# A change to a kernel

A Trainium2 kernel in raw Bass. Each change is traced through the code before it is run; then its result is given, and at the end why.

## The inputs

From the reference program:

~~~python
D_MODEL = 1024
BATCH = 1
SEQ = 1024
DEPTH = 1
N_MIXERS = 3
RMS_EPS = 1e-6
BLOCK = 128
NEG = -1e30
SWA_HEAD_DIM = 64
SWA_HEADS = D_MODEL // SWA_HEAD_DIM
SWA_KV_HEADS = SWA_HEADS // 8
SWA_GROUP = SWA_HEADS // SWA_KV_HEADS
WINDOW = 128
SB_HEAD_DIM = 64
SB_HEADS = D_MODEL // SB_HEAD_DIM
RET_QK_DIM = 256
RET_HEADS = D_MODEL // RET_QK_DIM
RET_V_DIM = 2 * RET_QK_DIM
D_FF = 4 * D_MODEL
N_A = len(range(0, DEPTH, N_MIXERS))
N_B = len(range(1, DEPTH, N_MIXERS))
N_C = len(range(2, DEPTH, N_MIXERS))
GRID_W = 64
CTX_LEN = 256
MLA_HEADS = 8
QK_NOPE = 64
QK_ROPE = 32
QK_DIM = QK_NOPE + QK_ROPE
V_DIM = 64
Q_LORA = 384
KV_LORA = 256
ROPE_THETA = 10000.0
Q_BLOCK = 128
F_GROUPS = 4
F_GROUP_DIM = 128
D_F = F_GROUPS * F_GROUP_DIM
OFF_Q = 0
OFF_KV = OFF_Q + Q_LORA
OFF_KPE = OFF_KV + KV_LORA
OFF_F = OFF_KPE + QK_ROPE
OFF_GA = OFF_F + D_F
OFF_GB = OFF_GA + D_MODEL
N_IN = OFF_GB + D_MODEL
N_EXPERTS = 16
D_EXPERT = 512
CAPACITY_FACTOR = 2
EPS = 1e-6
def setup_inputs(seed=0):
    out = dict(first_inputs(seed))
    for name, value in second_inputs(seed + 1).items():
        if name != "x":
            out[name + "_2"] = value
    return out
def setup_inputs(seed=0):
    import zlib
    import numpy as np
    out = dict(_drawn_inputs(seed))
    spreads = {}
    factors = {'attn_norm': 5.4,
     'mlp_norm': 3.021,
     'final_norm': 2.885,
     'swa_sinks': 2.858,
     'ctx_2': 8.0,
     'c_ctx_2': 8.0,
     'b_mod_2': 4.457,
     'norm1_g_2': 8.0,
     'q_a_norm_g_2': 8.0,
     'kv_a_norm_g_2': 8.0,
     'w_q_up_2': 4.603,
     'q_norm_g_2': 8.0,
     'k_norm_g_2': 8.0,
     'norm2_g_2': 8.0}
    for name, (base, spread) in spreads.items():
        noise = np.random.default_rng([zlib.crc32(name.encode()), seed]).standard_normal(out[name].shape)
        drawn = base * np.exp(spread * noise) if base else spread * noise
        out[name] = __import__('jax').numpy.asarray(drawn.astype(out[name].dtype))
    for name, factor in factors.items():
        out[name] = (out[name] * factor).astype(out[name].dtype)
    return out
~~~

## The kernel

This version passes the check below. Parts that the changes do not touch are left out, as marked.

~~~python
import itertools
from contextlib import ExitStack
import numpy as np
import concourse.bass as bass
from concourse import mybir
F32 = mybir.dt.float32
F32R = mybir.dt.float32r
U32 = mybir.dt.uint32
ALU = mybir.AluOpType
ACT = mybir.ActivationFunctionType
AX = mybir.AxisListType
P = 128
# ... lines 13 to 16 left out
KB = 1024
# ... lines 18 to 22 left out
O_X = O_HL + N_HL * 8 * KB
O_U = O_X + 32 * KB
O_V = O_U + 64 * KB
# ... lines 26 to 28 left out
        self.e, self.met = e, {}
    def wait_ge(self, sem, value):
        if self.met.get(id(sem), 0) < value:
            self.met[id(sem)] = value
            self.e.wait_ge(sem, value)
class Steps:
    def __init__(self, sem):
        self.sem, self.value, self.taken = sem, {}, 0
    def plan(self, *steps):
        for s in steps:
            assert s not in self.value, s
            self.value[s] = len(self.value) + 1
# ... lines 41 to 44 left out
    def one(self, *step):
        self.taken += 1
        assert self.value[step] == self.taken, (step, self.value[step], self.taken)
        return self.sem, 1
class Loads:
    def __init__(self, sem):
        self.sem = sem
    def at(self, n):
        return self.sem, 16 * n
class Stage:
    def __init__(self, sem, name, pool=True):
# ... lines 56 to 61 left out
def f(ap):
    return ap.bitcast(F32)
def mm3(e, o, l, r, first, last, skip=False):
    e.matmul(o, l[0], r[0], start=first, stop=False, skip_group_check=skip)
    e.matmul(o, l[0], r[1], start=False, stop=False, skip_group_check=skip)
    return e.matmul(o, l[1], r[0], start=False, stop=last, skip_group_check=skip)
def _program(nc, A, out, ctx):
    def sem(name):
        return ctx.enter_context(nc.semaphore(name))
    base = (nc.sbuf_base + 31) // 32 * 32
    ctx.enter_context(nc.sbuf_tensor("arena", [P, ARENA // 4], F32))
    psum = ctx.enter_context(nc.psum_tensor("psum", [P, 8, 512], F32))
    def at(name, shape, off, dt=F32):
        return nc.alloc_sbuf_tensor_at(name, [P] + list(shape), dt, offset=base + off)
    def pair(name, shape, off_hi, off_lo):
        return at(name + "_hi", shape, off_hi, F32R), at(name + "_lo", shape, off_lo, F32R)
    def bank(b, lo=0, hi=512):
        return psum[:, b, lo:hi]
# ... lines 80 to 102 left out
    consts, vec_in = Loads(sem("consts_in")), Loads(sem("vec_in"))
# ... lines 104 to 107 left out
    turn = [0]
    def next_banks(n=1, but=()):
        b = turn[0]
        while b + n > 8 or set(but) & set(range(b, b + n)):
            b = (b + 1) % 8
        turn[0] = (b + n) % 8
        return b
# ... lines 115 to 140 left out
    w_in = [Loads(sem(f"raw_in{i}")) for i in range(N_RAW + 23)]
# ... lines 142 to 173 left out
    def load_raw(sp, x):
# ... lines 175 to 178 left out
        sp.e.dma_start(x.buf(), A[x.name][x.i]).then_inc(w_in[x.slot].sem, 16)
# ... lines 180 to 214 left out
    def ch(t, k, c0=0, c1=1024):
        return t[0][:, k, c0:c1], t[1][:, k, c0:c1]
    class Norm:
# ... lines 218 to 242 left out
        def sums(self, pe):
            claim(pe, self.b_sum)
            last = (self.s.dve(self.name, "add", self.n - 1) if self.n > 1 else self.s.act(self.name, "sq", 0))
            pe.wait_ge(*last)
            for tb in range(self.nb):
                m = pe.e.matmul(psum[:, self.b_sum, tb:tb + 1], self.sq[0][:, tb * P:(tb + 1) * P], self.inv,
                                start=tb == 0, stop=tb == self.nb - 1, skip_group_check=True)
            m.then_inc(*self.s.pe.one(self.name, "sum"))
            hand_over(self.b_sum, 1, self.s.act(self.name, "sd"))
        def root(self, act, *marks):
            act.wait_ge(*self.s.pe(self.name, "sum"))
# ... lines 254 to 284 left out
    class NormH(Norm):
# ... lines 286 to 315 left out
        def sums(self, pe, i):
            claim(pe, self.b_sums[i])
            pe.wait_ge(*self.s.dve(self.name, "add", self.n - 1, i))
            for tb in range(4):
                m = pe.e.matmul(psum[:, self.b_sums[i], tb:tb + 1], self.sq[0][:, (4 * i + tb) * P:(4 * i + tb + 1) * P],
                                self.inv, start=tb == 0, stop=tb == 3, skip_group_check=True)
            m.then_inc(*self.s.pe.one(self.name, "sum", i))
            hand_over(self.b_sums[i], 1, self.s.act(self.name, "sd", i))
        def root(self, act, i):
            act.wait_ge(*self.s.pe(self.name, "sum", i))
# ... lines 326 to 340 left out
    class NormRow(NormH):
# ... lines 342 to 349 left out
        def sums(self, pe, i):
            claim(pe, self.b + i)
            pe.wait_ge(*self.s.dve(self.name, "add", self.n - 1, i))
            pe.e.matmul(bank(self.b + i), ones[:], self.sq[0][:, half(i)], start=True, stop=True).then_inc(
                *self.s.pe.one(self.name, "sum", i))
            hand_over(self.b + i, 1, self.s.act(self.name, "sd", i))
        def root(self, act, i):
            act.wait_ge(*self.s.pe(self.name, "sum", i))
# ... lines 358 to 364 left out
    x_in = [Loads(sem(f"x_in{i}")) for i in range(8)]
# ... lines 366 to 377 left out
    zeros = at("zeros", [512], O_V + 16 * KB, F32R)
# ... lines 379 to 395 left out
    def in_sp(sp):
        sp.e.dma_start(vec[:], A["vec"]).then_inc(vec_in.sem, 16)
        load_tile(sp, T_K)
        for k in range(8):
            sp.e.dma_start(X[:, k, :], A["xT"][:, k, :]).then_inc(x_in[k].sem, 16)
            if k == 0:
                load_tile(sp, T_V)
    def in_pool(pool):
        for dst, src in ((ident, "ident"), (ones, "ones"), (gq, "gq"), (gk, "gk"), (rope, "rope")):
            pool.e.dma_start(dst[:], A[src]).then_inc(consts.sem, 16)
# ... lines 406 to 425 left out
    def in_dve(dve):
        dve.e.memset(f(zeros[:]), 0.0).then_inc(*si.dve.one("zeros"))
# ... lines 428 to 455 left out
    def in_pe(pe):
        for b in kv_b:
            claim(pe, b)
        pe.wait_ge(*si.dve("zeros"))
# ... lines 460 to 497 left out
    bias_in = [Loads(sem(f"bias_in{i}")) for i in range(2)]
    spill_out = [Loads(sem(f"os_out{i}")) for i in range(2)]
    spill_in = [Loads(sem(f"os_in{i}")) for i in range(3)]
# ... lines 501 to 609 left out
    def swa_pool(pool):
        for z in range(2):
            pool.wait_ge(*si.pe("n1", "sum", 1))
            pool.e.dma_start(bS[z][:], A["bias"][z]).then_inc(bias_in[z].sem, 16)
        for j in range(-1, 6):
# ... lines 615 to 620 left out
            if j + 3 < 8:
                pool.wait_ge(*sw.dve("max", j + 1, 7, 1))
                pool.e.dma_start(bS[(j + 3) % 2][:], A["bias"][j + 3]).then_inc(bias_in[(j + 3) % 2].sem, 16)
# ... lines 624 to 630 left out
        for i in range(2):
            pool.wait_ge(*sw.pe("turn", 6, 7))
            pool.e.dma_start(X[:, 2 * i:2 * i + 2, :], A["xT"][:, 2 * i:2 * i + 2, :]).then_inc(xr_in[i].sem, 16)
# ... lines 634 to 636 left out
    def spill(pool, j, i):
        for x, o in enumerate((Ohi, Olo)):
            pool.e.dma_start(A["os"][x, j, :, half(i)].bitcast(F32R), o[:, half(i)]).then_inc(spill_out[i].sem, 16)
    def reload(pool, j):
        for x in range(2):
            pool.e.dma_start(O1[x][:, j, :], A["os"][x, j].bitcast(F32R)).then_inc(
# ... lines 643 to 728 left out
    def swa_dve(dve):
# ... lines 730 to 766 left out
        for j in range(-1, 9):
            for s in range(8):
# ... lines 769 to 823 left out
                if s == (1 if j == 7 else 0) and now:
                    dve.wait_ge(*(sw.act("exp", 7, 7, 1) if j == 7 else sw.act("sink", j)))
                    dve.e.tensor_tensor(sink_e, sink_e, ssum(j), ALU.add).then_inc(*sw.dve.one("sum", j))
                    dve.wait_ge(*sw.dve("sum", j))
# ... lines 828 to 953 left out
    mraw_in = [Loads(sem(f"mraw_in{i}")) for i in range(2)]
    dmraw_in = [Loads(sem(f"dmraw_in{i}")) for i in range(4)]
    srow_in, dsrow_in = Loads(sem("srow_in")), Loads(sem("dsrow_in"))
    xr_in = [Loads(sem(f"xr_in{i}")) for i in range(4)]
    x1r_out = [Loads(sem(f"x1r_out{i}")) for i in range(2)]
    ta_out = {i: Loads(sem(f"ta_out{i}")) for i in range(1, 8)}
# ... lines 960 to 964 left out
    turn[0] = 2
# ... lines 966 to 1144 left out
    def so_pool(pool):
        for i in range(2, 4):
            pool.wait_ge(*sw.pe("turn", 7, 7))
            pool.e.dma_start(X[:, 2 * i:2 * i + 2, :], A["xT"][:, 2 * i:2 * i + 2, :]).then_inc(xr_in[i].sem, 16)
        for n in range(8):
            if n > 1:
                pool.wait_ge(*x1r_out[n % 2].at(n // 2))
            for x in (half(0), half(1)) if n == 7 else (slice(0, 1024),):
                pool.wait_ge(*so.dve(n, 0 if x == half(0) else 1))
                pool.e.dma_start(A["x1r"][:, n, x], X[:, n, x]).then_inc(x1r_out[n % 2].sem, 16)
# ... lines 1155 to 1209 left out
    def copy_hi(act, i, k, x):
        act.wait_ge(*so.dve(f"sum{i}", k))
# ... lines 1212 to 1471 left out
    def up_pe(pe):
        for g in range(N_G):
            for i in THEN if g else FIRST:
# ... lines 1475 to 1480 left out
                for k in range(4):
                    if g == 0:
                        pe.wait_ge(*so.dve(f"lo{i}", k))
                    m = mm3(pe.e, bank(b), cols([x[:, half(h)] for x in w], k, 128), ch(B_OP[i], k, 0, 512),
                            k == 0 and i not in ONTO, k == 3, True)
                m.then_inc(*ml.pe.one("u", g, i))
                if (g, i) == (0, 1):
                    for y in range(2):
                        nm2.sums(pe, y)
# ... lines 1490 to 1500 left out
    def store(sp, g, i, buf, *marks):
# ... lines 1502 to 1505 left out
        sp.e.dma_start(A["ta"][i - 1, g // 2, :, half(g % 2)], buf[:]).then_inc(ta_out[i].sem, 16)
# ... lines 1507 to 1515 left out
    def up_sp(sp):
# ... lines 1517 to 1519 left out
        for g in range(N_G):
# ... lines 1521 to 1527 left out
            if g == 0:
                sp.wait_ge(*so.dve("lo4", 3))
                sp.e.dma_start(srow[:], A["c_b"]).then_inc(srow_in.sem, 16)
            if g < N_G - 1:
                for i in up_mods(g + 1):
                    if i > 33:
                        sp.wait_ge(*ml.dve("mod", 0, i - 2))
                    sp.e.dma_start(mraw[i % 2][:], A["w_mod"][i]).then_inc(mraw_in[i % 2].sem, 16)
# ... lines 1536 to 1555 left out
    def down_pool(pool):
        pool.wait_ge(*ml.pe("u", N_G - 1, 4))
        for i in range(2):
            pool.e.dma_start(dsrow[i][:], A[("c_b", "cc_b")[i]]).then_inc(dsrow_in.sem, 16)
# ... lines 1560 to 1562 left out
        for s in range(M_TO):
            if s in x_at:
                i = x_at[s]
                pool.wait_ge(*lo_mark(T_S[s]))
                pool.e.dma_start(X[:, 2 * i:2 * i + 2, :], A["x1r"][:, 2 * i:2 * i + 2, :]).then_inc(xr_in[i].sem, 16)
            for r in down_rows(s):
                if r > 3:
                    pool.wait_ge(*ml.dve("mod", *row_jobs(r - 4)[-1]))
                pool.e.dma_start(dmraw[r % 4][:], A["w_mod"][D_ROWS[r]]).then_inc(dmraw_in[r % 4].sem, 16)
# ... lines 1572 to 1635 left out
                e.tensor_tensor(buf(h, 0), buf(h, 0), buf(h, j), ALU.add).then_inc(*ml.dve.one(name, "add", h, j))
# ... lines 1637 to 1671 left out
    def down_pe(pe):
        def step(s, d, c2):
# ... lines 1674 to 1677 left out
            for h in range(2):
                m = mm3(pe.e, bank(b), cols([y[:, half(h)] for y in w], d, 128), [y[:, half(h)] for y in x],
# ... lines 1680 to 1698 left out
    CSH1, CSC1 = mod[:, 48:56], mod[:, 56:64]
    SCF = modb[:, 0:8]
    x1_out = [Loads(sem(f"x1_out{i}")) for i in range(4)]
    r1_out = Loads(sem("r1_out"))
    fn = Stage(sem, "final_norm", pool=False)
    g_b = [2, 4, 6, 0]
# ... lines 1705 to 1707 left out
    fn.pe.plan(("sums", 1), ("row", 1), ("sums", 0), ("row", 0))
# ... lines 1709 to 1723 left out
    def final_sums(pe, i):
# ... lines 1725 to 1730 left out
        m.then_inc(*fn.pe.one("sums", i))
# ... lines 1732 to 1738 left out
    def project(pe, gs, i, ks=range(8)):
        ws = [use(pe, T_F[g]) for g in gs]
        for k in ks:
            pe.wait_ge(*u_mark(k, i))
            for g, w in zip(gs, ws):
                if k == 0:
                    claim(pe, g_b[g] + i)
                m = mm3(pe.e, bank(g_b[g] + i), cols(w, k, 128), ch(U, k, 512 * i, 512 * i + 512), k == 0, k == 7)
# ... lines 1747 to 1755 left out
    def final_root(act, i):
        c = slice(4 * i, 4 * i + 4)
        act.wait_ge(*fn.pe("sums", i))
# ... lines 1759 to 1826 left out
        dve.e.reciprocal(r1, s1).then_inc(*fn.dve.one("r1"))
    ff = [at(f"ff{i}", [1024], O_V + 4 * i * KB) for i in range(2)]
    FF = [pair(f"FF{i}", [1024], O_V + (16 + 8 * i) * KB, O_V + (20 + 8 * i) * KB) for i in range(2)]
# ... lines 1830 to 1838 stand in the diff
    f2nd = at("f2nd", [512], O_V + 56 * KB)
    gx, ex, nE, y512 = small[:, 96:108], small[:, 108:117], small[:, 117:120], small[:, 120:123]
    FA = pair("FA", [2, 512], O_X, O_X + 4 * KB)
    FB = pair("FB", [2, 512], O_X + 8 * KB, O_X + 12 * KB)
    M64 = at("M64", [512], O_X + 16 * KB, F32R)
    W64 = at("W64", [1024], O_X + 18 * KB, F32R)
    B_E, B_E64, B_64 = g_b[1] + 1, g_b[3] + 1, g_b[3]
    cd_in, w64_in = Loads(sem("cd_in")), Loads(sem("w64_in"))
    fo = Stage(sem, "fourier", pool=False)
    fo.act.plan(("cd",))
    fo.dve.plan(("cd",), ("zero", 0), ("zero", 1), ("z64",))
    fo.pe.plan(("f", 0), ("f", 1), ("f", 2), ("chan", 0), ("chan", 1), ("f", 3), ("e", 0), ("pos", 0), ("chan", 2),
               ("chan", 3), ("e", 1), ("e", 2), ("pos", 1), ("pos", 2))
    T_F = [tile("w_f", g, fo.pe("f", g)) for g in range(4)]
# ... lines 1853 to 1855 left out
    def four_pool(pool):
        for k in (4, 5, 6, 7, 0, 1, 2, 3):
            for h in range(2):
                pool.wait_ge(*x2_mark(k, h))
            pool.e.dma_start(A["x1s"][:, k, :], X[:, k, :]).then_inc(x1_out[k // 2].sem, 16)
        pool.wait_ge(*fn.pe("sums", 0))
# ... lines 1862 to 1867 stand in the diff
                    ("e", 2), ("a", 1), ("b", 1), ("a", 2)):
        fo.act.plan((what, g), *([("alt", g, 0), ("alt", g, 1)] if what == "hi" else []))
    for what, g in (("fold", 0), ("fold", 1), ("lo", 0), ("lo", 1), ("z", 0), ("fold", 2), ("z", 1), ("lo", 2),
                    ("fold", 3), ("lo", 3), ("z", 2), ("z", 3), ("a", 0), ("b", 0), ("w64", 0), ("a", 1), ("b", 1),
                    ("a", 2)):
        if what == "fold":
            fo.dve.plan(("fe", g), ("fo", g), ("fold", g))
        else:
# ... lines 1876 to 1886 stand in the diff
            return slice(0, P), bank(g_b[2 * i]), FA[0][:, i, :]
        return slice(0, 96), bank(B_64), M64[:]
    def four_act(act):
        def second(g):
# ... lines 1891 to 1893 left out
            act.e.activation(f2nd[:], bank(g_b[g] + 1), ACT.Copy).then_inc(*fo.act.one("second", g))
        def hi(g):
# ... lines 1896 to 1899 left out
            for s in range(2):
                if g:
                    act.wait_ge(*fo.act("alt", g - 1, s))
                act.e.activation(alt[s][:], ff[g % 2][:, s:256:2], ACT.Copy, scale=(1.0, -1.0)[s],
                                 accum_out=gx[:, 3 * g + 1 + s:3 * g + 2 + s]).then_inc(*fo.act.one("alt", g, s))
        def edge(i):
            act.wait_ge(*fo.pe("e", 2 if i else 0))
            b, c, r = (B_E, 0, P) if i == 0 else (B_E64, 0, P) if i == 1 else (B_E64, 4, 96)
# ... lines 1908 to 1925 left out
            act.e.activation(d[r, 0:256:2], a[r, 0:256:2], ACT.Identity, bias=ex[r, 3 * i:3 * i + 1])
            act.e.activation(d[r, 1:256:2], a[r, 1:256:2], ACT.Identity, bias=nE[r, i:i + 1])
            act.e.activation(d[r, 256:512], a[r, 256:512], ACT.Copy).then_inc(*fo.act.one("a", i))
# ... lines 1929 to 1935 stand in the diff
        hi(0)
        hi(1)
        second(2)
# ... lines 1939 to 1948 left out
        act.wait_ge(*w64_in.at(1))
# ... lines 1950 to 1953 left out
        sines(0)
# ... lines 1955 to 1958 left out
        sines(1)
# ... lines 1960 to 1972 left out
    def four_dve(dve):
        e = dve.e
        def fold(g):
            x, a, b = ff[g % 2], bank(g_b[g]), f2nd
# ... lines 1977 to 1985 left out
            e.tensor_tensor(fo_[:, 1:512], a[:, 1:512], b[:, 511:0:-1], ALU.subtract).then_inc(*fo.dve.one("fo", g))
            dve.wait_ge(*fo.dve("fe", g))
            e.tensor_copy(gx[:, 3 * g:3 * g + 1], fe[:, 256:257])
# ... lines 1989 to 2014 left out
        def sines_lo(i):
            dve.wait_ge(*fo.act("b", i))
            e.tensor_tensor(FB[1][:, i, :], bank(g_b[2 * i] + 1), f(FB[0][:, i, :]), ALU.subtract).then_inc(
# ... lines 2018 to 2024 stand in the diff
        e.memset(f(Z64[0][:]), 0.0)
        e.memset(f(Z64[1][:]), 0.0).then_inc(*fo.dve.one("z64"))
        fold(0)
# ... lines 2028 to 2051 left out
    def four_pe(pe):
        def over_channels(g):
            x = FF[g % 2]
            pe.wait_ge(*fo.dve("fold", g))
# ... lines 2056 to 2063 stand in the diff
            b, c, r = (B_E, 0, P) if i == 0 else (B_E64, 0, P) if i == 1 else (B_E64, 4, 96)
# ... lines 2065 to 2072 stand in the diff
            ws = [use(pe, t) for t in T_DFT]
            pe.wait_ge(*fo.dve("z", 2 * i + 1))
            for n in range(8):
                b, c, o = g_b[2 * i] + n // 4, 256 * (n % 4), 256 * (n % 4 // 2)
                m = mm3(pe.e, bank(b, o, o + 256), [y[:, n * P:n * P + P] for y in Z[i]],
                        [y[:, c:c + 256] for y in ws[n // 4]], n % 2 == 0, n % 2 == 1)
            m.then_inc(*fo.pe.one("pos", i))
            hand_over(g_b[2 * i], 1, fo.dve("a", i))
            hand_over(g_b[2 * i] + 1, 1, fo.dve("b", i))
        def middle_rows():
            w = use(pe, T_DFT[0])
            for n in range(4):
                o = 256 * (n // 2)
                m = mm3(pe.e, psum[0:96, B_64, o:o + 256], [y[:, n, :] for y in Z64],
# ... lines 2087 to 2098 left out
        hand_over(g_b[1], 1, fo.dve("z", 1))
        over_channels(2)
        over_channels(3)
        gate_b(pe, 0, 0)
# ... lines 2103 to 2105 left out
        hand_over(B_E64, 1, fo.act("e", 2))
        over_positions(1)
        middle_rows()
        gate_b(pe, 0, 1)
    cT = at("cT", [8, 256], O_V + 8 * KB)
    HC = at("HC_hi", [8, 256], O_V, F32R)
    HCl = [at(f"HC_lo{i}", [4, 256], O_V + (28 + 28 * i) * KB, F32R) for i in range(2)]
    csq = [at(f"csq{i}", [256], O_V + (32 + i) * KB) for i in range(2)]
    ctmp = [at(f"ctmp{i}", [256], O_V + (34 + i) * KB) for i in range(2)]
# ... lines 2115 to 2117 left out
    ctx_in = Loads(sem("ctx_in"))
    ts_out = [Loads(sem(f"ts_out{i}")) for i in range(2)]
    gb = Stage(sem, "gate_b", pool=False)
    gmraw = [at(f"gmraw{i}", [512], O_V + (16 + 2 * i) * KB) for i in range(4)]
    gsrow = at("gsrow", [1024], O_V + 24 * KB)
    gmraw_in = [Loads(sem(f"gmraw_in{i}")) for i in range(4)]
    gsrow_in = Loads(sem("gsrow_in"))
    wsum = [at(f"wsum{i}", [512], O_X + (22 + 2 * i) * KB) for i in range(2)]
    sines = [at(f"sines{i}", [512], O_X + (26 + 2 * i) * KB) for i in range(2)]
    gb_b, fo_b = {}, {}
    T_GB, T_FO = [], []
# ... lines 2129 to 2151 stand in the diff
            gb.dve.plan(("wsum", j + 2))
# ... lines 2153 to 2163 stand in the diff
        T_FO.append(tile("w_fo", j, gb.pe("fo", j), 512))
        tiles[T_FO[j]].folded = wsum[j % 2][:], gb.dve("wsum", j)
    gb.dve.plan(*[("mod", 92 + i) for i in range(4)], *[("late", i) for i in range(3)])
    def hc(k):
        return HC[:, k, :], HCl[k // 4][:, k % 4, :]
    def gates_b_pool(pool):
        pool.wait_ge(*fo.pe("pos", 2))
        pool.wait_ge(*fo.dve("w64", 0))
        pool.e.dma_start(cT[:], A["ctxT"]).then_inc(ctx_in.sem, 16)
        pool.e.dma_start(gsrow[:], A["c_b"]).then_inc(gsrow_in.sem, 16)
        gate_mods_in(pool, 0)
        for j in range(8):
            pool.wait_ge(*gb.dve("ts", j))
            pool.e.dma_start(A["ts"][j], tsb[j % 2][:]).then_inc(ts_out[j % 2].sem, 16)
            if j:
                gate_mods_in(pool, j)
    def gate_mods_in(pool, j):
        for i in range(4):
            if j:
                pool.wait_ge(*gb.dve("mod", 60 + 4 * j + i))
            pool.e.dma_start(gmraw[i][:], A["w_mod"][64 + 4 * j + i]).then_inc(gmraw_in[i].sem, 16)
# ... lines 2185 to 2200 left out
    def gates_b_act(act):
        for j in range(8):
            if j == 1:
                act.wait_ge(*gsrow_in.at(1))
                act.e.activation(gsrow[:], gsrow[:], ACT.Silu).then_inc(*gb.act.one("silu"))
                for k in range(8):
                    nc_.square(act, k, cT[:, k, :], ctx_in.at(1))
            make_hi(act, T_GB[j] + 3)
            for i in range(2):
# ... lines 2210 to 2212 left out
                act.e.activation(gbs[j % 2][:, half(i)], bank(gb_b[j, i]), ACT.Sigmoid).then_inc(
                    *gb.act.one("gb", j, i))
            act.wait_ge(*gb.pe("sines", j))
            if j > 1:
                act.wait_ge(*gb.dve("fo", j - 2))
            act.e.activation(sines[j % 2][:], bank(fo_b[j, 1]), ACT.Copy).then_inc(*gb.act.one("sines", j))
# ... lines 2219 to 2229 stand in the diff
        dve.wait_ge(*gb.act("sines", j))
        if j > 1:
            dve.wait_ge(*ts_out[j % 2].at(j // 2))
# ... lines 2233 to 2236 left out
        dve.e.tensor_copy(t[:, 512:513], psum[:, B_512, j:j + 1]).then_inc(*gb.dve.one("fo", j))
# ... lines 2238 to 2240 left out
    def gates_b_dve(dve):
        for j in range(8):
            if j == 1:
                for k in range(1, 8):
                    nc_.add(dve, k)
            make_lo(dve, T_FO[j] + 3)
            merge_four(dve, j)
            if j < 6:
# ... lines 2249 to 2264 stand in the diff
        late_modulation(dve)
    def gate_b(pe, j, i):
        w, b = use(pe, T_GB[j]), gb_b[j, i]
        claim(pe, b)
        for k in range(8):
            m = mm3(pe.e, bank(b), cols(w, k, 128), ch(U, k, 512 * i, 512 * i + 512), k == 0, k == 7)
        m.then_inc(*gb.pe.one("gb", j, i))
        hand_over(b, 1, gb.act("gb", j, i))
    def fourier_out(pe, j):
        w, (a, b) = use(pe, T_FO[j]), (fo_b[j, 0], fo_b[j, 1])
        claim(pe, b)
        pe.wait_ge(*fo.dve("b", 1))
        for i in range(2):
            m = mm3(pe.e, bank(b), cols(w, 2 + i, 128), ch(FB, i, 0, 512), i == 0, i == 1)
        m.then_inc(*gb.pe.one("sines", j))
        hand_over(b, 1, gb.act("sines", j))
        claim(pe, a)
        pe.wait_ge(*fo.dve("a", 1))
        for i in range(2):
            mm3(pe.e, bank(a), cols(w, i, 128), ch(FA, i, 0, 512), i == 0, False)
# ... lines 2285 to 2287 left out
        if j == 0:
            claim(pe, B_512)
        else:
            pe.wait_ge(*gb.dve("fo", j - 1))
        to = psum[:, B_512, j:j + 1]
        for i in range(2):
            pe.e.matmul(to, wsum[j % 2][:, i * P:i * P + P], y512[:, i:i + 1], start=i == 0, stop=False)
        pe.e.matmul(to, f(W64[0:64, j * P:j * P + P]), y512[0:64, 2:3], start=False, stop=True).then_inc(
            *gb.pe.one("fo", j))
# ... lines 2297 to 2310 stand in the diff
    ck = pair("ck", [2, TA], O_V + 8 * KB, O_V + 18 * KB)
    qs = [at(f"qs{i}", [1024], O_X + 4 * i * KB) for i in range(2)]
    ks = [at(f"ks{i}", [TA], O_X + (8 + 5 * i) * KB) for i in range(2)]
# ... lines 2314 to 2317 left out
    ga_out = [Loads(sem(f"ga_out{i}")) for i in range(2)]
# ... lines 2319 to 2322 left out
    for k in range(3):
        for i in range(2):
            la_b["q", k, i] = next_banks()
# ... lines 2326 to 2331 left out
    for k in range(2):
        for i in range(3):
            la_b["k", k, i] = next_banks()
# ... lines 2335 to 2339 left out
    sum_b = next_banks()
    for i in range(3):
        kp_b[i] = next_banks()
        if i == 2:
            la.pe.plan(("sums",))
# ... lines 2345 to 2348 left out
    kt_b = next_banks(2)
# ... lines 2350 to 2353 left out
    def plan_ga(j):
        for i in range(2):
            ga_b[j, i] = 3 + i if j > 4 else next_banks()
# ... lines 2357 to 2359 left out
    def ga_act(act, j, between=None):
# ... lines 2361 to 2370 left out
        act.e.dma_start(A["gas"][j], gas[s][:]).then_inc(ga_out[s].sem, 16)
    def ga_pe(pe, j, between=None):
        w = use(pe, T_GA[j])
        for i in range(2):
            b = ga_b[j, i]
            claim(pe, b)
            for k in range(8):
                m = mm3(pe.e, bank(b), cols(w, k, 128), ch(U, k, 512 * i, 512 * i + 512), k == 0, k == 7)
# ... lines 2379 to 2382 left out
    def latent_pe(pe):
        for k in range(3):
            w = use(pe, T_QA[k])
            for i in range(2):
                b = la_b["q", k, i]
                claim(pe, b)
                for kc in range(8):
                    m = mm3(pe.e, bank(b), cols(w, kc, 128), ch(U, kc, 512 * i, 512 * i + 512), kc == 0, kc == 7)
                m.then_inc(*la.pe.one("q", k, i))
                hand_over(b, 1, la.dve("q", k, i))
        for k in range(2):
            w = use(pe, T_KVA[k])
            for i in range(3):
                b = la_b["k", k, i]
                claim(pe, b)
                for kc in range(8):
                    if i < 2:
                        m = mm3(pe.e, bank(b), cols(w, kc, 128), ch(U, kc, 512 * i, 512 * i + 512), kc == 0, kc == 7)
                    else:
                        pe.wait_ge(*gb.dve("cl", kc))
                        m = mm3(pe.e, bank(b, 0, 256), cols(w, kc, 128), hc(kc), kc == 0, kc == 7)
# ... lines 2404 to 2407 left out
        for i, (c0, c1) in enumerate(K_COLS):
            b = kp_b[i]
            claim(pe, b)
            for kc in range(8):
                for x in range(2):
                    m = pe.e.matmul(psum[0:64, b, 0:c1 - c0], w[:, 64 * kc:64 * kc + 64],
                                    ch(U, kc, c0, c1)[x] if i < 2 else hc(kc)[x],
                                    start=(kc, x) == (0, 0), stop=(kc, x) == (7, 1))
                n = 8 * i + kc
                if n < 18:
# ... lines 2418 to 2423 left out
                    if n == 17:
                        z.then_inc(*la.pe.one("sums"))
# ... lines 2426 to 2465 left out
    def latent_dve(dve):
# ... lines 2467 to 2486 left out
        dve.wait_ge(*la.pe("sums"))
# ... lines 2488 to 2504 left out
    for i3 in range(3):
        for n2 in range(4):
            q_b[i3, n2] = next_banks()
# ... lines 2508 to 2511 left out
    for n in range(10):
        k_b[n] = next_banks()
# ... lines 2514 to 2518 left out
    hd.pool.plan(*[(x + "k",) for x in ("gain", "rot0", "rot1", "cos", "sum")], ("tcos",), ("tsin0",), ("tsin1",))
    for who, nb in (("q", 8), ("k", 10)):
# ... lines 2521 to 2523 left out
        for n in range(nb):
# ... lines 2525 to 2527 left out
            else:
                hd.pool.plan(*[(x + who, n) for x in ("rot0", "rot1", "cos", "sum")])
# ... lines 2530 to 2542 left out
    def heads_pe(pe):
        for i3 in range(3):
            w = use(pe, T_QUP[i3])
            for n2 in range(4):
                b = q_b[i3, n2]
                claim(pe, b)
                for i in range(2):
                    n = 2 * n2 + i
                    for k in range(3):
                        m = mm3(pe.e, bank(b, 256 * i, 256 * i + 256), cqb(k, n * P, n * P + P), cols(w, k, 256),
# ... lines 2553 to 2558 left out
        for n in range(10):
            b = k_b[n]
            claim(pe, b)
            for k in range(2):
                m = mm3(pe.e, bank(b), ch(ck, k, n * P, n * P + P), cols(w, k, 512), k == 0, k == 1)
# ... lines 2564 to 2572 left out
    def v_pe(pe, n):
# ... lines 2574 to 2576 left out
        for k in range(2):
            m = mm3(pe.e, bank(v_b[n]), ch(ck, k, n * P, n * P + P), cols(w, k, 512), k == 0, k == 1)
# ... lines 2579 to 2635 left out
        act.e.activation(d, s, ACT.Copy, scale=rk[:, n:n + 1]).then_inc(*hd.act.one("v", n))
# ... lines 2637 to 2706 left out
    def rotate(pool, D, cos, sin, step):
        Dr, sr = (x.rearrange("p n (a s i) -> p n a s i", a=2, s=2) for x in (D, sin))
# ... lines 2709 to 2713 left out
        pool.e.tensor_tensor(D, D, cos, ALU.mult).then_inc(*hd.pool.one(*step("cos")))
        pool.wait_ge(*hd.pool(*step("cos")))
        pool.e.tensor_tensor(D, D, rot[:].rearrange("p (n d) -> p n d", n=8), ALU.add).then_inc(
            *hd.pool.one(*step("sum")))
# ... lines 2718 to 2741 left out
    qT = [pair(f"qT{i}", [1024], hl_place(1 + i), hl_place(1 + i) + 4 * KB) for i in range(2)]
    kT2 = [pair("kT2_0", [TA], hl_place(0), O_X + 24 * KB), pair("kT2_1", [TA], O_V + 10 * KB, O_V + 15 * KB)]
# ... lines 2744 to 3084 left out
                dve.e.tensor_tensor(lo[:], bank(t_bank("turn", n)), f(hi[:]), ALU.subtract).then_inc(
                    *at_s.dve.one("turn", n))
# ... lines 3087 to 3117 left out
    r1_in = Loads(sem("r1_in"))
    x1_in = [Loads(sem(f"x1_in{i}")) for i in range(4)]
    ga_in = [Loads(sem(f"ga_in{i}")) for i in range(3)]
    ts_in = [Loads(sem(f"ts_in{i}")) for i in range(3)]
# ... lines 3122 to 3124 left out
    turn[0] = 2
# ... lines 3126 to 3186 left out
    wr_in = Loads(sem("wr_in"))
# ... lines 3188 to 3193 left out
    def merge_pool(pool):
        def gates(j):
            if j > 2:
                pool.wait_ge(*mg.dve("sum", j - 3))
            pool.e.dma_start(gal[j % 3][:], A["gas"][j]).then_inc(ga_in[j % 3].sem, 16)
            if j > 2:
                pool.wait_ge(*mg.dve("lo", j - 3))
            pool.e.dma_start(tsl[j % 3][:], A["ts"][j]).then_inc(ts_in[j % 3].sem, 16)
        pool.e.dma_start(wr[:], A["w_r"]).then_inc(wr_in.sem, 16)
# ... lines 3203 to 3209 left out
        def rows(i):
            pool.wait_ge(*x1_out[i].at(2))
            pool.e.dma_start(X[:, 2 * i:2 * i + 2, :], A["x1s"][:, 2 * i:2 * i + 2, :]).then_inc(x1_in[i].sem, 16)
# ... lines 3213 to 3217 left out
        pool.e.dma_start(r1b[:], A["r1s"].to_broadcast([P, 1024])).then_inc(r1_in.sem, 16)
# ... lines 3219 to 3226 left out
    def merge_act(act):
        for j in range(8):
            make_hi(act, T_AO[min(j, 5)] + 4)
            if j < 7:
                act.wait_ge(*mg.dve("sum", j))
                act.e.activation(M[0][:, j, :], tsl[j % 3][:], ACT.Copy).then_inc(*mg.act.one("hi", j))
        for i in range(2):
            act.wait_ge(*mg.dve("sum", 7, i))
# ... lines 3235 to 3423 left out
    row_out = [Loads(sem(f"row_out{i}")) for i in range(5)]
# ... lines 3425 to 3483 left out
    def router_dve(dve):
# ... lines 3485 to 3509 left out
        e.tensor_reduce(su8, aff[:], AX.X, ALU.add).then_inc(*rt.dve.one("sum"))
        dve.wait_ge(*rt.dve("sum"))
# ... lines 3512 to 3567 left out
    def router_pe(pe):
        nm4.sums(pe, 0)
# ... lines 3570 to 3574 left out
        nm4.sums(pe, 1)
# ... lines 3576 to 3623 left out
    xe = [pair(f"xe{i}", [8, P], O_U + (8 + 8 * i) * KB, O_U + (12 + 8 * i) * KB) for i in range(2)]
    hs = at("hs", [512], O_U + 24 * KB)
    hv = at("hv", [512], O_U + 26 * KB)
    hT = [pair("hT", [4, P], O_U + 28 * KB, O_U + 30 * KB)] * 15 + [pair("hT_last", [4, P], O_U, O_U + 2 * KB)]
    ye = [at(f"ye{i}", [1024], O_U + (32 + 4 * i) * KB) for i in range(2)]
    xg_in = [Loads(sem(f"xg_in{i}")) for i in range(2)]
    ye_out = [Loads(sem(f"ye_out{i}")) for i in range(2)]
    left_out = [Loads(sem(f"left_out{i}")) for i in range(2)]
    h3 = at("h3", [P], O_U + 4 * KB)
    moe = Stage(sem, "moe", pool=False)
    xe_b, gu_b, ht_b, ye_b = next_banks(2), [next_banks() for _ in range(3)], next_banks(), next_banks(2)
# ... lines 3635 to 3652 left out
            steps(("turn" if steps == moe.pe.plan else "xe", 0, h))
# ... lines 3654 to 3692 left out
    for i in range(15):
        free = [mg.pe("ao", 7, 1)]
        if i not in BEFORE:
            free += [rt.pe("logits", 1), mg.pe("n4", "sum", 1), mg.dve("lo", 7, 1)]
# ... lines 3697 to 3717 left out
    def gather(pool, e_):
# ... lines 3719 to 3728 left out
        pool.e.indirect_dma_start(
            out=xg[i][:], out_offset=None, in_=A["h2s"],
# ... lines 3731 to 3871 left out
    def moe_pe(pe):
# ... lines 3873 to 3882 left out
        def gate_up(e_, c):
# ... lines 3884 to 3887 left out
            for y in range(2):
# ... lines 3889 to 3893 left out
                for k2 in range(2):
                    k = 2 * c + k2
                    m = mm3(pe.e, bank(gu_bank(e_, y)), [x[:, k, :] for x in xe[e_ % 2]], cols(w, k2, 512), k == 0, k == 7)
# ... lines 3897 to 3915 left out
        for e_ in range(16):
# ... lines 3917 to 3926 left out
            for c, j in LAST if e_ == 15 else [(c, j) for c in range(4) for j in range(2)]:
# ... lines 3928 to 3934 left out
                else:
                    w = use(pe, T_D[e_, c])
                    m = mm3(pe.e, bank(down_b[e_] + j), [x[:, c, :] for x in hT[e_]], cols(w, j, 512), c == 0, c == 3)
# ... lines 3938 to 3977 left out
def slopes():
    return np.exp2(-8.0 * np.arange(1, 17, dtype=np.float32) / 16).astype(np.float32)
def constants():
    c = {"ident": np.eye(128, dtype=np.float32), "ones": np.ones((128, 128), np.float32)}
    qi, kj = np.arange(128)[:, None], np.arange(256)[None, :]
    dist = (128 + qi - kj).astype(np.float32)
    ok = (dist >= 0) & (dist < 128)
    sl = slopes()
    b = np.stack([np.where(ok, -sl[h] * dist, np.float32(-1e30)) for h in range(16)]).astype(np.float32)
    c["bias"] = np.ascontiguousarray(np.stack([b[:8], b[8:]], 1).transpose(0, 2, 1, 3))
    inv = (1.0 / (np.float32(10000.0) ** (np.arange(8, dtype=np.float32) / np.float32(8)))).astype(np.float32)
    t = np.arange(1024)
    def tab(pos):
        a = pos.astype(np.float32)[:, None] * inv[None]
        return np.concatenate([a, a], -1)
    ang = np.concatenate([tab(t // 64), tab(t % 64)], -1)
    sgn = np.tile(np.concatenate([-np.ones(8), np.ones(8)]), 2).astype(np.float32)
    r = np.concatenate([np.cos(ang), np.sin(ang) * sgn], -1).astype(np.float32)
    c["rope"] = np.ascontiguousarray(r.reshape(8, 128, 64).transpose(1, 0, 2))
# ... lines 3997 to 4008 stand in the diff
    so[0] = 1 - 2 * (np.arange(256) % 2)
    c["dft_t"] = np.ascontiguousarray(np.stack([np.concatenate([y[0:128], y[128:256], z[0:128], z[128:256]], 1)
                                                for y, z in ((np.cos(even), np.cos(odd)), (np.sin(even), so))])
                                      ).astype(np.float32)
    return c
def lay_out(x, attn_norm, mlp_norm, final_norm, swa_w_qkv, swa_sinks, swa_w_o, mlp_w_up, mlp_w_down,
# ... lines 4015 to 4027 left out
    v = np.zeros((128, 128), np.float32)
# ... lines 4029 to 4033 left out
    v[:, 112:117] = np.array([EPS, 1 / 1024, 1 / 384, 1 / 256, 1 / 96], np.float32)
    v[:, 117:120] = np.array([1 / 1024, EPS / 1024, EPS * EPS], np.float32)
# ... lines 4036 to 4062 left out
    mirrored = np.zeros((4, 64, 1024), np.float32)
    mirrored[:, 1:] = w[:, :64:-1]
    r["w_fo"] = cols(np.concatenate([w[:, 0:64].reshape(256, 1024), mirrored.reshape(256, 1024)]), 128)
    r["w_f64"] = np.zeros((96, 1024), np.float32)
# ... lines 4067 to 4077 left out
def kernel(**inputs):
# ... lines 4079 to 4081 left out
    arrays, A = {}, {}
    for name, a in lay_out(**{k: np.asarray(v) for k, v in inputs.items()}).items():
        arrays[f"in_{name}"] = a
        A[name] = nc.dram_tensor(f"in_{name}", a.shape, F32, kind="ExternalInput").ap()
    for name, shape in SCRATCH.items():
        A[name] = nc.dram_tensor(name, shape, F32, kind="Internal").ap()
    out = nc.dram_tensor("out_0", (1024, 1024), F32, kind="ExternalOutput").ap()
    build(nc, A, out)
    r = _run(nc, [arrays], core_ids=[0])
    return r.results[0]["out_0"].reshape(1, 1024, 1024)
~~~

## The check

Each version is built for the chip and then run in the instruction-level simulator with its race detector on. The run must end, and the outputs must be finite and agree with the reference within bounds. A version can fail by a data race, a semaphore race, a deadlock, NaN or inf, wrong values, a read of memory that it has not written, or a refusal by the build. The simulator fills memory that was never written with NaN and refuses most reads of bytes that still belong to an earlier tile.

## Change 1, to the kernel above

~~~diff
--- before.py
+++ after.py
@@ -1830,9 +1830,10 @@
     Z = [pair(f"Z{i}", [1024], o, o + 4 * KB) for i, o in enumerate((O_V + 32 * KB, O_V + 48 * KB))]
     Z64 = pair("Z64", [4, 96], O_V + 8 * KB, O_V + 10 * KB)
     w64r = at("w64r", [1024], O_V + 12 * KB)
-    cd = pair("cd", [130], O_V + 40 * KB, O_V + 40 * KB + 544)
-    cdr = at("cdr", [422], O_V + 40 * KB + 1088)
-    C_E, C_64 = 130, 322
+    cd = pair("cd", [256], O_V + 40 * KB, O_V + 41 * KB)
+    cdr = at("cdr", [256], O_V + 42 * KB)
+    cde = at("cde", [292], O_V + 58 * KB)
+    C_E, C_64 = 0, 192
     fe = at("fe", [512], O_V + 43 * KB)
     fo_ = at("fo", [512], O_V + 45 * KB)
     alt = [at(f"alt{i}", [P], O_V + 47 * KB + 512 * i) for i in range(2)]
@@ -1862,6 +1863,7 @@
         pool.e.dma_start(cdr[:], A["dft_c"]).then_inc(cd_in.sem, 16)
         pool.wait_ge(*fn.dve("r1"))
         pool.e.dma_start(A["r1s"].rearrange("a (b p) -> p (a b)", p=P), r1, allow_slow_non_contiguous=True).then_inc(r1_out.sem, 16)
+        pool.e.dma_start(cde[:], A["dft_e"]).then_inc(cd_in.sem, 16)
         pool.e.dma_start(w64r[0:96], A["w_f64"]).then_inc(w64_in.sem, 16)
     for what, g in (("second", 0), ("second", 1), ("hi", 0), ("hi", 1), ("second", 2), ("z", 0), ("z", 1), ("hi", 2),
                     ("second", 3), ("e", 0), ("hi", 3), ("z", 2), ("z", 3), ("w64", 0), ("a", 0), ("b", 0), ("e", 1),
@@ -1876,11 +1878,11 @@
             fo.dve.plan((what, g))
     def z_views(g, x):
         z = Z[g // 2][x][:].rearrange("p (b n h c) -> p b n h c", b=2, n=4, h=2)[:, :, :, g % 2, :]
-        b = psum[:, g_b[g]:g_b[g] + 2, 0:264].rearrange("p b (n c) -> p b n c", c=66)
+        b = psum[:, g_b[g]:g_b[g] + 2, 0:512].rearrange("p b (n c) -> p b n c", c=128)
         return z, b[:, :, :, 0:64]
     def z64_views(g, x):
         z = Z64[x][:].rearrange("p n (r c) -> p n r c", r=3)[:, :, :, g]
-        b = psum[:, g_b[g], 0:264].rearrange("p (n c) -> p n c", c=66)[:, :, 64:65]
+        b = psum[:, g_b[g], 0:512].rearrange("p (n c) -> p n c", c=128)[:, :, 64:65]
         return z, b.to_broadcast([P, 4, 3])
     def cos_rows(i):
         if i < 2:
@@ -1929,7 +1931,7 @@
         def sines(i):
             act.e.activation(FB[0][:, i, :], bank(g_b[2 * i] + 1), ACT.Copy).then_inc(*fo.act.one("b", i))
         act.wait_ge(*cd_in.at(1))
-        act.e.activation(cd[0][:], cdr[:, 0:130], ACT.Copy).then_inc(*fo.act.one("cd"))
+        act.e.activation(cd[0][:], cdr[:], ACT.Copy).then_inc(*fo.act.one("cd"))
         make_hi(act, T_F[3])
         second(0)
         second(1)
@@ -2018,7 +2020,7 @@
                 *fo.dve.one("b", i))
         make_lo(dve, T_F[3])
         dve.wait_ge(*fo.act("cd"))
-        e.tensor_tensor(cd[1][:], cdr[:, 0:130], f(cd[0][:]), ALU.subtract).then_inc(*fo.dve.one("cd"))
+        e.tensor_tensor(cd[1][:], cdr[:], f(cd[0][:]), ALU.subtract).then_inc(*fo.dve.one("cd"))
         dve.wait_ge(*fn.dve("lo", 7, 0))
         for i in range(2):
             e.memset(ff[i][:, 512:513], 0.0).then_inc(*fo.dve.one("zero", i))
@@ -2056,8 +2058,8 @@
             pe.wait_ge(*fo.dve("cd"))
             pe.wait_ge(*fo.dve("lo", g))
             for n in range(8):
-                b, c, w, o = g_b[g] + n // 4, 66 * (n // 4), 66 - 2 * (n // 4), 66 * (n % 4)
-                m = mm3(pe.e, bank(b, o, o + w), [y[:, n * P:n * P + P] for y in x], [y[:, c:c + w] for y in cd],
+                b, c, o = g_b[g] + n // 4, 128 * (n // 4), 128 * (n % 4)
+                m = mm3(pe.e, bank(b, o, o + 128), [y[:, n * P:n * P + P] for y in x], [y[:, c:c + 128] for y in cd],
                         True, True)
             m.then_inc(*fo.pe.one("chan", g))
         def edge(i):
@@ -2065,8 +2067,9 @@
             gs = (2 * i, 2 * i + 1) if i < 2 else range(4)
             for g in gs:
                 pe.wait_ge(*fo.act("alt", g, 1))
+                pe.wait_ge(*cd_in.at(2))
                 o = C_E + 64 * (g % 2) if i < 2 else C_64 + 3 - g
-                m = pe.e.matmul(psum[0:r, b, c:c + 3], cdr[:, o:o + r], gx[:, 3 * g:3 * g + 3], start=g == gs[0],
+                m = pe.e.matmul(psum[0:r, b, c:c + 3], cde[:, o:o + r], gx[:, 3 * g:3 * g + 3], start=g == gs[0],
                                 stop=g == gs[-1])
             m.then_inc(*fo.pe.one("e", i))
         def over_positions(i):
@@ -2129,23 +2132,22 @@
     B_512 = B_E
     turn[0] = B_64
     nc_ = Norm("nc", gb, 8, csq, INV1024, width=TC, but=(B_512,))
-    turn[0] = g_b[2]
+    turn[0], taken = g_b[2], (B_512,)
     gb.dve.plan(("wsum", 0), ("wsum", 1))
     for j in range(8):
         if j == 1:
             gb.act.plan(("silu",))
             gb.act.plan(*[("nc", "sq", k) for k in range(8)])
             gb.dve.plan(*[("nc", "add", k) for k in range(1, 8)])
-        if j == 2:
-            gb.pe.plan(("nc", "sum"))
         if j == 4:
             nc_.plan_banks((B_512,))
+            taken = (B_512, nc_.b)
             gb.pe.plan(("nc", "row"))
         for i in range(2):
-            gb_b[j, i] = next_banks(1, (B_512,)) if j else (g_b[1], g_b[0])[i]
+            gb_b[j, i] = next_banks(1, taken) if j else (g_b[1], g_b[0])[i]
         for i in range(2):
-            fo_b[j, i] = next_banks(1, (B_512,)) if j else (g_b[0] + 1, B_E64)[i]
-        gb.pe.plan(("gb", j, 0), ("gb", j, 1), ("sines", j), ("fo", j))
+            fo_b[j, i] = next_banks(1, taken) if j else (g_b[0] + 1, B_E64)[i]
+        gb.pe.plan(("gb", j, 0), *([("nc", "sum")] if j == 2 else []), ("gb", j, 1), ("sines", j), ("fo", j))
         gb.act.plan(("gb", j, 0), ("gb", j, 1), ("sines", j))
         gb.dve.plan(("fo", j), ("ts", j))
         if j < 6:
@@ -2153,11 +2155,13 @@
         if j == 2:
             gb.act.plan(("nc", "sd"))
             gb.dve.plan(("nc", "rs"), ("nc", "dg"))
-        if j == 4:
-            for k in range(8):
+        if j in (4, 5):
+            for k in range(4 * j - 16, 4 * j - 12):
                 gb.dve.plan(("ct", k))
                 gb.act.plan(("ch", k))
-                gb.dve.plan(("cl", k))
+                if k % 4:
+                    gb.dve.plan(("cl", k - 1))
+            gb.dve.plan(("cl", 4 * j - 13))
         if j:
             gb.dve.plan(*[("mod", 60 + 4 * j + i) for i in range(4)])
         T_GB.append(tile("w_gb", j, gb.pe("gb", j, 1)))
@@ -2219,11 +2223,15 @@
             if j == 2:
                 nc_.root(act)
             make_hi(act, T_FO[j] + 3)
-            if j == 4:
-                for k in range(8):
+            if j in (4, 5):
+                for k in range(4 * j - 16, 4 * j - 12):
                     act.wait_ge(*gb.dve("ct", k))
                     act.e.activation(HC[:, k, :], ctmp[k % 2][:], ACT.Identity,
                                      bias=CSH1[:, k:k + 1]).then_inc(*gb.act.one("ch", k))
+    def context_lo(dve, k):
+        dve.wait_ge(*gb.act("ch", k))
+        dve.e.scalar_tensor_tensor(HCl[k // 4][:, k % 4, :], ctmp[k % 2][:], CSH1[:, k:k + 1], f(HC[:, k, :]),
+                                   ALU.add, ALU.subtract).then_inc(*gb.dve.one("cl", k))
     def merge_four(dve, j):
         t, a, b = tsb[j % 2], bank(fo_b[j, 0]), sines[j % 2]
         dve.wait_ge(*gb.pe("fo", j))
@@ -2249,16 +2257,16 @@
                 fold_weights(dve, j + 2)
             if j == 2:
                 nc_.diag(dve, cdg)
-            if j == 4:
+            if j in (4, 5):
                 dve.wait_ge(*gb.pe("nc", "row"))
-                for k in range(8):
+                for k in range(4 * j - 16, 4 * j - 12):
                     if k > 1:
                         dve.wait_ge(*gb.dve("cl", k - 2))
                     dve.e.scalar_tensor_tensor(ctmp[k % 2][:], cT[:, k, :], CSC1[:, k:k + 1], bank(nc_.b, 0, 256),
                                                ALU.mult, ALU.mult).then_inc(*gb.dve.one("ct", k))
-                    dve.wait_ge(*gb.act("ch", k))
-                    dve.e.scalar_tensor_tensor(HCl[k // 4][:, k % 4, :], ctmp[k % 2][:], CSH1[:, k:k + 1], f(HC[:, k, :]),
-                                               ALU.add, ALU.subtract).then_inc(*gb.dve.one("cl", k))
+                    if k % 4:
+                        context_lo(dve, k - 1)
+                context_lo(dve, 4 * j - 13)
             if j:
                 gate_mods(dve, j - 1)
         gate_mods(dve, 7)
@@ -2297,14 +2305,15 @@
         hand_over(a, 1, gb.dve("fo", j))
     def gates_b_pe(pe):
         for j in range(8):
-            if j == 2:
-                nc_.sums(pe)
             if j == 4:
                 nc_.rows(pe, cdg)
                 hand_over(nc_.b, 1, gb.dve("ct", 7))
             if j:
-                for i in range(2):
-                    gate_b(pe, j, i)
+                gate_b(pe, j, 0)
+            if j == 2:
+                nc_.sums(pe)
+            if j:
+                gate_b(pe, j, 1)
             fourier_out(pe, j)
         hand_over(B_512, 1, gb.dve("fo", 7))
     cq = [pair(f"cq{k}", [1024], O_V + (32 + 8 * k) * KB, O_V + (36 + 8 * k) * KB) for k in range(3)]
@@ -3997,12 +4006,12 @@
     n = np.arange(128)
     a = 2 * np.pi * (np.outer(n, n) % 128) / 128
     s = 1.0 / np.sqrt(1024.0 * 128.0)
-    d = np.zeros((128, 422), np.float64)
-    d[:, 0:65], d[:, 66:130] = np.cos(a[:, 0:65]) * s, np.sin(a[:, 0:64]) * s
-    d[:, 130:194] = d[:, 258:322] = d[:, 0:64]
-    for o in (325, 357, 389):
-        d[:, o] = d[:, 64]
-    c["dft_c"] = d.astype(np.float32)
+    c["dft_c"] = np.concatenate([np.cos(a) * s, np.sin(a) * s], -1).astype(np.float32)
+    d = np.zeros((128, 292), np.float32)
+    d[:, 0:64] = d[:, 128:192] = c["dft_c"][:, 0:64]
+    for o in (195, 227, 259):
+        d[:, o] = c["dft_c"][:, 64]
+    c["dft_e"] = d
     n, m = np.arange(256)[:, None], np.arange(256)[None, :]
     even, odd = (2 * np.pi * (n * t % 1024) / 1024 for t in (2 * m, 2 * m + 1))
     so = np.sin(odd)
~~~

### Trace

1. Hunks in order.
 - `cd` grows to two 1 KiB tensors at O_V+40 and +41 KB. `cdr` shrinks to `[256]` at +42 KB. New `cde` `[292]` sits at +58 KB. C_E and C_64 become 0 and 192.
 - `four_pool` gains a DMA of `A["dft_e"]` into `cde`, counted on `cd_in`.
 - `z_views` and `z64_views` use stride 128 in place of 66.
 - The `cd` hi and lo copies take all of `cdr[:]`.
 - `over_channels` uses width 128 at offset `128*(n%4)`.
 - `edge` reads `cde` and waits `cd_in.at(2)`.
 - The gate plan gains `taken`, moves `("nc","sum")` behind `("gb",2,0)`, and spreads `ct`/`ch`/`cl` over j = 4 and 5.
 - `gates_b_act`, `gates_b_dve` and `gates_b_pe` follow the plan, with a new `context_lo`.
 - `constants` builds `dft_c` with 256 columns and `dft_e` with 292.

2. Bytes. `cd` hi is 40–41 KB, lo 41–42, `cdr` 42–43, and `fe` starts at 43. Z[0] ends at 40 KB. `cde` takes 1168 bytes from 58 KB, behind `f2nd` (56–58). HCl[1] covers 56–60 KB, but it is written only from `cl 4` at j = 5. `gates_b_pool` waits `fo.pe("pos", 2)` before loading `cT`, and `cl` depends on `cT`. PE plans `("e", 2)` before `("pos", 2)`, and the Trainium skill states that matmuls start and complete in program order. So the last read of `cde` precedes the HCl[1] write. What earlier code held at +58 KB is left out and cannot be judged.

3. Does the wider product stay in one bank? For n = 3 and n = 7, o = 384 and the end is 512, exactly one bank. For n = 0..3 the weights are columns 0:128 (cosine); for n = 4..7 they are 128:256 (sine). `z_views` takes 4 chunks of 128 and keeps 0:64 of each, the same cosine and sine columns as before. `z64_views` reads column 64 of the cosine bank, formerly also index 64 of each 66. Every mm3 uses start and stop True, True over its own columns, so clearing has_written does not touch completed data. This closes.

4. Does `edge` read the same matrix? Old base 130 held cos 0:64, zeros, then cos 0:64 at +128. New base 0 has 0:64 and 128:192 filled, zeros between. Old single columns 325, 357, 389 less 322 give 3, 35, 67; new 195, 227, 259 less 192 give the same. The largest read is 195+96 = 291, inside 292. For i < 2 it is 64+128 = 192. Values agree.

5. Who counts on `cd_in`? The producers are, on the Pool queue:
 `pool.e.dma_start(cdr[:], A["dft_c"]).then_inc(cd_in.sem, 16)`
 `pool.wait_ge(*fn.dve("r1"))`, then the r1s store, then
 `pool.e.dma_start(cde[:], A["dft_e"]).then_inc(cd_in.sem, 16)`.
 The consumers are `act.wait_ge(*cd_in.at(1))`, value 16, before copying `cdr`, and PE's `cd_in.at(2)`, value 32.
 Question: can 16 be met with increments from the `cde` load? Pool never waits on `cd_in` between the two. Its only wait between them is on `fn.dve("r1")`, produced by the reciprocal of the final norm. Printed lines of that norm (`final_root` waits `fn.pe("sums", i)`) mention no `cd_in`. ScalarE's `cd_in.at(1)` wait stands in `four_act`, and no printed line orders it before `r1`. The r1s store posts on `r1_out` and Pool does not wait for it.

6. Does the common queue order the two loads? The Trainium skill (DMA page) says each transfer's engines finish independently and that two DMAs in flight on one semaphore let "≥ 16" pass before the first has landed, because early completions of the second fill the count. Being on one queue is not completion order. If the `cdr` load has 12 engines done and the `cde` load has posted 4, ScalarE reads incomplete `cdr`. PE's wait for 32 is sound, as both must be complete. The wait for 16 is not. This suspicion stays open as a fault.

7. Is this unlike the other shared semaphores? The printed `x1r_out` loop waits `at(n // 2)` before issuing load n, so no partial target has two transfers in flight. `x1_out[i]` is waited in `merge_pool` at 2, its full count. Before the change `cd_in` had one printed producer. The new line makes the target 16 ambiguous.

8. The moved norm sum. Plan for j = 2: gb(2,0), nc sum, gb(2,1), sines, fo. Issue: `gate_b(pe, j, 0)`, `nc_.sums(pe)`, `gate_b(pe, j, 1)`, `fourier_out`. They agree. With turn = g_b[3] = 0, `b_sum` is naturally bank 0. Banks for j = 1 are 6, 7, 0, 1 and for j = 2 are 2, 3, 4, 6 (5 skipped). So gb(2,0) in bank 2 does not interfere, and bank 0 is last claimed by fo(1). At j = 3 gb(3,1) takes bank 0 after the handover to `sd`. ScalarE's root at j = 2 follows its sines(2) copy, whose producer comes after the sum. No cycle.

9. `taken`. At j = 4 turn is 3, so `nc_.b` would be bank 3. Then j = 4 uses 4, 6, 7, 0; j = 5 uses 1, 2, 4, 6; j = 6 uses 7, 0, 1, 2; j = 7 uses 4, 6, 7, 0. Bank 3 survives until `ct 7` at j = 5, the mark it is handed over with. Turn ends at 1 rather than 7, and the printed later uses go through `next_banks` and `claim`. Closes on the printed lines.

10. The split context loop on VectorE. j = 4: ct0, ct1, cl0, ct2, cl1, ct3, cl2, then cl(16−13 = 3). j = 5: ct4, ct5, cl4, ct6, cl5, ct7, cl6, cl7. The plan lists the same. ct2 waits cl0, already issued. ct4 waits cl2, earlier. cl k waits `gb.act("ch", k)`, and ScalarE's ch k waits ct k. ctmp[k%2] is read by ch k and cl k before ct k+2, and cl k itself waited for ch k. No cycle and no reuse hazard. PE's later `gb.dve("cl", kc)` still covers both halves.

11. Weighing. Layout, values, plan order and banks close. What stays is the first-target wait on `cd_in`: two transfers may be outstanding, and increments of either can satisfy value 16. A race detector meets this at the ScalarE wait, as a semaphore fault ahead of any data consequence. The remaining doubt is whether the detector treats same-queue transfers as ordered; nothing printed makes them so. The forecast is a semaphore race.

Verdict before the run: it fails with a semaphore race (chance of passing: 12 in 100).

### Result

The version failed with a semaphore race.

~~~text
SemaphoreRace: Pool (I-1849) increments semaphore 186:cd_in from 16 to 32 and is not ordered after Activation (I-3638)'s wait for it >= 16, which can be met by Pool (I-1846) (incremented it to 16) and also by this update: on hardware the wait may pass after either.
~~~

## Trying a fix

Step 6 already found this fault. Pool I-1846 is the `cdr` load that takes `cd_in` to 16, I-1849 the `cde` load that takes it to 32, and Activation I-3638 the wait for 16 that either can meet. The second load has to wait for the first one's full count.

~~~diff
--- before.py
+++ after.py
@@ -1864,4 +1864,5 @@
         pool.wait_ge(*fn.dve("r1"))
         pool.e.dma_start(A["r1s"].rearrange("a (b p) -> p (a b)", p=P), r1, allow_slow_non_contiguous=True).then_inc(r1_out.sem, 16)
+        pool.wait_ge(*cd_in.at(1))
         pool.e.dma_start(cde[:], A["dft_e"]).then_inc(cd_in.sem, 16)
         pool.e.dma_start(w64r[0:96], A["w_f64"]).then_inc(w64_in.sem, 16)
~~~

Pool now issues the `cde` load only after `cd_in` has reached 16, which only the `cdr` load can supply. Its increment is ordered after the one that ScalarE's wait counts, so the ambiguity is gone. PE's wait for 32 still covers both loads. Pool waits for its own earlier transfer, which closes no cycle, and no semaphore is added. What remains is a hidden fault, chiefly an earlier use of `O_V + 58 * KB` in a left-out line. Chance of passing: 84 in 100.

The patched version passed the check.

The pass confirms that Pool's wait for the first load's full count closes the race, and no second fault showed; the patched version was not run on a chip. The patch cures the fault. It gives up any overlap of the `cdr` load with the `cde` and `w64r` loads, which Pool now issues only after `cdr` has landed. The printed lines show no other place that has to be mended.

## Why change 1 failed

The rule comes from the message and the Trainium skill's DMA page. For a `>=` wait that counts a DMA, another DMA's increment that it does not count must be ordered after that wait or after the increments that it counts; being issued later on the same queue gives neither.

In the earlier passing kernel `cdr` held every table column, and its load was the only printed producer on `cd_in`.

A chip is exposed too. The skill page reports stale data on trn2 from two in-flight DMAs sharing a semaphore, and a common queue does not order completion. The `r1` wait may make an actual stale read rare; this was not run.

The trace in hindsight. The forecast was right. Steps 5 and 6 decided it.

Step 7's printed wait does not by itself show "so no partial target has two transfers in flight". In `so_pool` the trip n = 7 waits once, `at(3)` or 48, then issues two stores on `x1r_out[1]`, which bring 64 and 80 with no semaphore wait on the first between them. Whether anything waits for 64 is left out.

Step 9 is false in "the printed later uses go through `next_banks` and `claim`". `plan_ga` sets `ga_b[j, i] = 3 + i if j > 4 else next_banks()`, so for j > 4 the banks are fixed at 3 and 4. `ga_pe` still claims them.

The result settles step 11's doubt for this wait: the checker does not take the increments of these two loads on the Pool queue as ordered. The patched version's pass agrees with the closings of steps 3, 4, 8, 9 and 10. Step 2's earlier contents at +58 KB, and step 8's `b_sum` and step 9's `nc_.b`, rested on left-out lines.

To carry over. When a second DMA reuses the semaphore of a first, as when a load is split in two, check every wait for the first count: unless the second DMA is issued only after that wait has passed, or after the first DMA's full count has arrived, it needs its own semaphore, or the wait has to take the full count of both.
